# Splitting the last sample-group output chunk into two column halves from matmul to store, and regrouping two small mLSTM row steps on the tensor engine

A Trainium2 kernel in raw Bass, reviewed for correctness before it was run.

## The reference

~~~python
import jax, jax.numpy as jnp
from jax import lax
import numpy as np
D_MODEL = 2048
BATCH = 1
SEQ = 128
DEPTH = 1
DEC_BATCH = 1
DEC_SEQ = 128
PAST_LEN = 128
GRID_W = 64
NORM_EPS = 1e-6
M_HEADS = 4
M_QK = 128
M_V = 256
M_CHUNK = 64
M_QK_W = M_HEADS * M_QK
M_V_W = M_HEADS * M_V
M_GATES = 4 * M_HEADS
A_HEADS = 16
A_KV = 4
A_GROUP = A_HEADS // A_KV
A_HD = 64
A_Q_W = A_HEADS * A_HD
A_KV_W = A_KV * A_HD
WINDOW = 128
ROPE_THETA = 10000.0
D_FF = 5632
N_MOD = 9
IN_SIZES = (M_QK_W, M_QK_W, M_V_W, M_V_W, M_GATES, A_Q_W, A_KV_W, A_KV_W, D_MODEL, D_MODEL)
IN_COLS = 2 * M_QK_W + 2 * M_V_W + M_GATES + A_Q_W + 2 * A_KV_W + 2 * D_MODEL
kernel_name = 'hybrid_mlstm_swa_flow_step'
def rms_norm(x, w):
    xf = x.astype(jnp.float32)
    y = xf * lax.rsqrt(jnp.mean(xf * xf, axis=-1, keepdims=True) + NORM_EPS)
    return (y * w.astype(jnp.float32)).astype(x.dtype)
def modulation(cond, ada_w, ada_b):
    mod = jax.nn.silu(cond) @ ada_w + ada_b
    return jnp.split(mod[..., None, :], N_MOD, axis=-1)
def modulate(h, shift, scale):
    return h * (1 + scale) + shift
def swiglu(h, wi, wo):
    g, u = jnp.split(h @ wi, 2, axis=-1)
    return (jax.nn.silu(g) * u) @ wo
def ffn_sublayer(x, shift, scale, gate, norm_w, wi, wo):
    return x + 0.5 * gate * swiglu(modulate(rms_norm(x, norm_w), shift, scale), wi, wo)
def mixer_inputs(x, shift, scale, norm_w, w_in):
    z = modulate(rms_norm(x, norm_w), shift, scale) @ w_in
    idx, acc = [], 0
    for s in IN_SIZES[:-1]:
        acc += s
        idx.append(acc)
    return jnp.split(z, idx, axis=-1)
def rope_1d(x, pos):
    nf = x.shape[-1] // 2
    inv = ROPE_THETA ** (-jnp.arange(nf, dtype=jnp.float32) / nf)
    ang = pos.astype(jnp.float32)[:, None] * inv
    cos = jnp.cos(ang)[:, None, :]
    sin = jnp.sin(ang)[:, None, :]
    xf = x.astype(jnp.float32)
    x1, x2 = xf[..., :nf], xf[..., nf:]
    return jnp.concatenate([x1 * cos - x2 * sin, x1 * sin + x2 * cos], axis=-1).astype(x.dtype)
def axial_rope(x):
    n_tok = x.shape[1]
    rows = n_tok // GRID_W
    row = jnp.repeat(jnp.arange(rows), GRID_W)
    col = jnp.tile(jnp.arange(GRID_W), rows)
    half = A_HD // 2
    return jnp.concatenate([rope_1d(x[..., :half], row), rope_1d(x[..., half:], col)], axis=-1)
def mlstm_scan(q, k, v, ig, lf, C0, n0, m0):
    bsz, nh, n_tok, _ = q.shape
    nc = n_tok // M_CHUNK
    def chunks(a):
        return jnp.moveaxis(a.reshape(a.shape[:2] + (nc, M_CHUNK) + a.shape[3:]), 2, 0)
    tril = jnp.tril(jnp.ones((M_CHUNK, M_CHUNK), dtype=bool))
    def step(carry, inp):
        C, n, m = carry
        qc, kc, vc, ic, fc = inp
        b = jnp.cumsum(fc, axis=-1)
        dmat = jnp.where(tril, b[..., :, None] - b[..., None, :] + ic[..., None, :], -jnp.inf)
        inter = b + m[..., None]
        m_t = jnp.maximum(inter, jnp.max(dmat, axis=-1))
        s = jnp.einsum('bhtd,bhsd->bhts', qc, kc) * jnp.exp(dmat - m_t[..., None])
        decay = jnp.exp(inter - m_t)
        num = jnp.einsum('bhts,bhsv->bhtv', s, vc) + decay[..., None] * jnp.einsum('bhvd,bhtd->bhtv', C, qc)
        den = jnp.sum(s, axis=-1) + decay * jnp.einsum('bhd,bhtd->bht', n, qc)
        h = num / jnp.maximum(jnp.abs(den), jnp.exp(-m_t))[..., None]
        b_last = b[..., -1]
        g = b_last[..., None] - b + ic
        m_new = jnp.maximum(b_last + m, jnp.max(g, axis=-1))
        wk = jnp.exp(g - m_new[..., None])
        carry_decay = jnp.exp(b_last + m - m_new)
        C_new = carry_decay[..., None, None] * C + jnp.einsum('bhsv,bhsd->bhvd', vc * wk[..., None], kc)
        n_new = carry_decay[..., None] * n + jnp.einsum('bhs,bhsd->bhd', wk, kc)
        return (C_new, n_new, m_new), h
    (C, n, m), h = lax.scan(step, (C0, n0, m0), (chunks(q), chunks(k), chunks(v), chunks(ig), chunks(lf)))
    h = jnp.moveaxis(h, 0, 2).reshape(bsz, nh, n_tok, M_V)
    return h, C, n, m
def mlstm_branch(mq, mk, mv, mo, mg, gate_b, norm_w, C0, n0, m0):
    bsz, n_tok, _ = mq.shape
    f32 = jnp.float32
    def heads(a, d):
        return a.reshape(bsz, n_tok, M_HEADS, d).transpose(0, 2, 1, 3).astype(f32)
    q = heads(mq, M_QK) * (M_QK ** -0.5)
    k = heads(mk, M_QK)
    v = heads(mv, M_V)
    g = (mg.astype(f32) + gate_b.astype(f32)).transpose(0, 2, 1)
    i_f, f_f, i_b, f_b = jnp.split(g, 4, axis=1)
    C0, n0, m0 = C0.astype(f32), n0.astype(f32), m0.astype(f32)
    h_f, C_f, n_f, m_f = mlstm_scan(q, k, v, i_f, jax.nn.log_sigmoid(f_f), C0[:, 0], n0[:, 0], m0[:, 0])
    def rev(a):
        return jnp.flip(a, axis=2)
    h_b, C_b, n_b, m_b = mlstm_scan(rev(q), rev(k), rev(v), rev(i_b), rev(jax.nn.log_sigmoid(f_b)),
                                    C0[:, 1], n0[:, 1], m0[:, 1])
    h = h_f + rev(h_b)
    h = h * lax.rsqrt(jnp.mean(h * h, axis=-1, keepdims=True) + NORM_EPS)
    h = h.transpose(0, 2, 1, 3).reshape(bsz, n_tok, M_V_W) * norm_w.astype(f32)
    h = h * jax.nn.sigmoid(mo.astype(f32))
    states = (jnp.stack([C_f, C_b], axis=1), jnp.stack([n_f, n_b], axis=1), jnp.stack([m_f, m_b], axis=1))
    return h.astype(mq.dtype), states
def attn_qkv(aq, ak, av, q_norm_w, k_norm_w):
    bsz, n_tok, _ = aq.shape
    q = rms_norm(aq.reshape(bsz, n_tok, A_HEADS, A_HD), q_norm_w)
    k = rms_norm(ak.reshape(bsz, n_tok, A_KV, A_HD), k_norm_w)
    v = av.reshape(bsz, n_tok, A_KV, A_HD)
    return q, k, v
def context_attention(q, k, v, sink):
    bsz, n_tok = q.shape[:2]
    qg = q.reshape(bsz, n_tok, A_KV, A_GROUP, A_HD)
    s = jnp.einsum('btkgd,bskd->bkgts', qg, k, preferred_element_type=jnp.float32) * (A_HD ** -0.5)
    sk = jnp.broadcast_to(sink.astype(jnp.float32).reshape(1, A_KV, A_GROUP, 1, 1), s.shape[:-1] + (1,))
    p = jax.nn.softmax(jnp.concatenate([s, sk], axis=-1), axis=-1)[..., :-1]
    o = jnp.einsum('bkgts,bskd->btkgd', p.astype(v.dtype), v)
    return o.reshape(bsz, n_tok, A_Q_W)
def latent_attention(q, k, v, ck, cv, sink):
    bsz, n_tok = q.shape[:2]
    W = WINDOW
    nb = n_tok // W
    n_ctx = ck.shape[1]
    qb = q.reshape(bsz, nb, W, A_KV, A_GROUP, A_HD)
    pad = ((0, 0), (W, W), (0, 0), (0, 0))
    kb = jnp.pad(k, pad).reshape(bsz, nb + 2, W, A_KV, A_HD)
    vb = jnp.pad(v, pad).reshape(bsz, nb + 2, W, A_KV, A_HD)
    kw = jnp.concatenate([kb[:, :-2], kb[:, 1:-1], kb[:, 2:]], axis=2)
    vw = jnp.concatenate([vb[:, :-2], vb[:, 1:-1], vb[:, 2:]], axis=2)
    scale = A_HD ** -0.5
    s_loc = jnp.einsum('bnikgd,bnjkd->bkgnij', qb, kw, preferred_element_type=jnp.float32) * scale
    blk = jnp.arange(nb)[:, None, None]
    qpos = blk * W + jnp.arange(W)[None, :, None]
    kpos = (blk - 1) * W + jnp.arange(3 * W)[None, None, :]
    valid = (jnp.abs(kpos - qpos) <= WINDOW) & (kpos >= 0) & (kpos < n_tok)
    s_loc = jnp.where(valid, s_loc, -jnp.inf)
    s_ctx = jnp.einsum('bnikgd,bskd->bkgnis', qb, ck, preferred_element_type=jnp.float32) * scale
    sk = jnp.broadcast_to(sink.astype(jnp.float32).reshape(1, A_KV, A_GROUP, 1, 1, 1), s_loc.shape[:-1] + (1,))
    p = jax.nn.softmax(jnp.concatenate([s_loc, s_ctx, sk], axis=-1), axis=-1)
    p_loc = p[..., :3 * W].astype(v.dtype)
    p_ctx = p[..., 3 * W:3 * W + n_ctx].astype(v.dtype)
    o = jnp.einsum('bkgnij,bnjkd->bnikgd', p_loc, vw) + jnp.einsum('bkgnis,bskd->bnikgd', p_ctx, cv)
    return o.reshape(bsz, n_tok, A_Q_W)
def merge_branches(hm, ha, gm, ga, w_proj_m, w_proj_a, w_out):
    return (jax.nn.sigmoid(gm) * (hm @ w_proj_m) + jax.nn.sigmoid(ga) * (ha @ w_proj_a)) @ w_out
def setup_inputs(seed: int = 0) -> dict:
    key = jax.random.key(seed)
    ks = jax.random.split(key, 40)
    f32 = jnp.float32
    def nrm(k, shape, scale):
        return jax.random.normal(k, shape, f32) * scale
    gate_b = jnp.concatenate([
        nrm(ks[30], (DEPTH, M_HEADS), 0.1),
        3.0 + nrm(ks[31], (DEPTH, M_HEADS), 0.5),
        nrm(ks[32], (DEPTH, M_HEADS), 0.1),
        3.0 + nrm(ks[33], (DEPTH, M_HEADS), 0.5)], axis=-1)
    return {
        'x_prompt': nrm(ks[0], (BATCH, SEQ, D_MODEL), 1.0),
        'x_sample': nrm(ks[1], (DEC_BATCH, DEC_SEQ, D_MODEL), 1.0),
        'cache_attn_k': nrm(ks[2], (DEC_BATCH, DEPTH, PAST_LEN, A_KV, A_HD), 1.0),
        'cache_attn_v': nrm(ks[3], (DEC_BATCH, DEPTH, PAST_LEN, A_KV, A_HD), 1.0),
        'state_mlstm_C': nrm(ks[4], (DEC_BATCH, DEPTH, 2, M_HEADS, M_V, M_QK), 1.0),
        'state_mlstm_n': nrm(ks[5], (DEC_BATCH, DEPTH, 2, M_HEADS, M_QK), 1.0),
        'state_mlstm_m': nrm(ks[6], (DEC_BATCH, DEPTH, 2, M_HEADS), 1.0),
        'c': nrm(ks[7], (DEC_BATCH, D_MODEL), 1.0),
        'c_ctx': nrm(ks[8], (D_MODEL,), 1.0),
        'ada_w': nrm(ks[9], (DEPTH, D_MODEL, N_MOD * D_MODEL), D_MODEL ** -0.5),
        'ada_b': nrm(ks[10], (DEPTH, N_MOD * D_MODEL), 0.01),
        'norm_ffn1_w': 1.0 + nrm(ks[11], (DEPTH, D_MODEL), 0.05),
        'ffn1_wi': nrm(ks[12], (DEPTH, D_MODEL, 2 * D_FF), D_MODEL ** -0.5),
        'ffn1_wo': nrm(ks[13], (DEPTH, D_FF, D_MODEL), D_FF ** -0.5),
        'norm_mix_w': 1.0 + nrm(ks[14], (DEPTH, D_MODEL), 0.05),
        'w_in': nrm(ks[15], (DEPTH, D_MODEL, IN_COLS), D_MODEL ** -0.5),
        'mlstm_gate_b': gate_b,
        'mlstm_norm_w': 1.0 + nrm(ks[16], (DEPTH, M_V_W), 0.05),
        'attn_q_norm_w': 1.0 + nrm(ks[17], (DEPTH, A_HD), 0.05),
        'attn_k_norm_w': 1.0 + nrm(ks[18], (DEPTH, A_HD), 0.05),
        'attn_sink': nrm(ks[19], (DEPTH, A_HEADS), 0.5),
        'w_proj_m': nrm(ks[20], (DEPTH, M_V_W, D_MODEL), M_V_W ** -0.5),
        'w_proj_a': nrm(ks[21], (DEPTH, A_Q_W, D_MODEL), A_Q_W ** -0.5),
        'w_out': nrm(ks[22], (DEPTH, D_MODEL, D_MODEL), D_MODEL ** -0.5),
        'norm_ffn2_w': 1.0 + nrm(ks[23], (DEPTH, D_MODEL), 0.05),
        'ffn2_wi': nrm(ks[24], (DEPTH, D_MODEL, 2 * D_FF), D_MODEL ** -0.5),
        'ffn2_wo': nrm(ks[25], (DEPTH, D_FF, D_MODEL), D_FF ** -0.5),
    }
def reference(x_prompt, x_sample, cache_attn_k, cache_attn_v, state_mlstm_C, state_mlstm_n, state_mlstm_m,
              c, c_ctx, ada_w, ada_b, norm_ffn1_w, ffn1_wi, ffn1_wo, norm_mix_w, w_in, mlstm_gate_b,
              mlstm_norm_w, attn_q_norm_w, attn_k_norm_w, attn_sink, w_proj_m, w_proj_a, w_out,
              norm_ffn2_w, ffn2_wi, ffn2_wo):
    f32 = jnp.float32
    xc = x_prompt
    bp = x_prompt.shape[0]
    zero_C = jnp.zeros((bp, 2, M_HEADS, M_V, M_QK), f32)
    zero_n = jnp.zeros((bp, 2, M_HEADS, M_QK), f32)
    zero_m = jnp.zeros((bp, 2, M_HEADS), f32)
    ks_out, vs_out, Cs_out, ns_out, ms_out = [], [], [], [], []
    for l in range(DEPTH):
        sh1, sc1, g1, sh2, sc2, g2, sh3, sc3, g3 = modulation(c_ctx, ada_w[l], ada_b[l])
        xc = ffn_sublayer(xc, sh1, sc1, g1, norm_ffn1_w[l], ffn1_wi[l], ffn1_wo[l])
        mq, mk, mv, mo, mg, aq, ak, av, gm, ga = mixer_inputs(xc, sh2, sc2, norm_mix_w[l], w_in[l])
        hm, (C_l, n_l, m_l) = mlstm_branch(mq, mk, mv, mo, mg, mlstm_gate_b[l], mlstm_norm_w[l],
                                           zero_C, zero_n, zero_m)
        q, k, v = attn_qkv(aq, ak, av, attn_q_norm_w[l], attn_k_norm_w[l])
        ha = context_attention(q, k, v, attn_sink[l])
        xc = xc + g2 * merge_branches(hm, ha, gm, ga, w_proj_m[l], w_proj_a[l], w_out[l])
        xc = ffn_sublayer(xc, sh3, sc3, g3, norm_ffn2_w[l], ffn2_wi[l], ffn2_wo[l])
        ks_out.append(k)
        vs_out.append(v)
        Cs_out.append(C_l)
        ns_out.append(n_l)
        ms_out.append(m_l)
    y_prompt = xc
    new_attn_k = jnp.stack(ks_out, axis=1)
    new_attn_v = jnp.stack(vs_out, axis=1)
    new_mlstm_C = jnp.stack(Cs_out, axis=1)
    new_mlstm_n = jnp.stack(ns_out, axis=1)
    new_mlstm_m = jnp.stack(ms_out, axis=1)
    xs = x_sample
    for l in range(DEPTH):
        sh1, sc1, g1, sh2, sc2, g2, sh3, sc3, g3 = modulation(c, ada_w[l], ada_b[l])
        xs = ffn_sublayer(xs, sh1, sc1, g1, norm_ffn1_w[l], ffn1_wi[l], ffn1_wo[l])
        mq, mk, mv, mo, mg, aq, ak, av, gm, ga = mixer_inputs(xs, sh2, sc2, norm_mix_w[l], w_in[l])
        hm, _ = mlstm_branch(mq, mk, mv, mo, mg, mlstm_gate_b[l], mlstm_norm_w[l],
                             state_mlstm_C[:, l], state_mlstm_n[:, l], state_mlstm_m[:, l])
        q, k, v = attn_qkv(aq, ak, av, attn_q_norm_w[l], attn_k_norm_w[l])
        q = axial_rope(q)
        k = axial_rope(k)
        ha = latent_attention(q, k, v, cache_attn_k[:, l], cache_attn_v[:, l], attn_sink[l])
        xs = xs + g2 * merge_branches(hm, ha, gm, ga, w_proj_m[l], w_proj_a[l], w_out[l])
        xs = ffn_sublayer(xs, sh3, sc3, g3, norm_ffn2_w[l], ffn2_wi[l], ffn2_wo[l])
    y_sample = xs
    return (y_prompt, y_sample, new_attn_k, new_attn_v, new_mlstm_C, new_mlstm_n, new_mlstm_m)
_drawn_inputs = setup_inputs
def setup_inputs(seed=0):
    import zlib
    import numpy as np
    out = dict(_drawn_inputs(seed))
    spreads = {}
    factors = {'cache_attn_k': 2.826,
     'state_mlstm_n': 6.27,
     'state_mlstm_m': 2.808,
     'norm_ffn1_w': 2.733,
     'mlstm_norm_w': 6.427,
     'attn_q_norm_w': 8.0,
     'attn_sink': 64.0,
     'norm_ffn2_w': 3.252}
    for name, (base, spread) in spreads.items():
        noise = np.random.default_rng([zlib.crc32(name.encode()), seed]).standard_normal(out[name].shape)
        drawn = base * np.exp(spread * noise) if base else spread * noise
        out[name] = __import__('jax').numpy.asarray(drawn.astype(out[name].dtype))
    for name, factor in factors.items():
        out[name] = (out[name] * factor).astype(out[name].dtype)
    return out
~~~

## The kernel before

This version passed the check below.

Parts that the change does not touch are left out, as marked.

~~~python
from contextlib import ExitStack
import numpy as np
import concourse.bass as bass
from concourse import mybir
F32 = mybir.dt.float32
F32R = mybir.dt.float32r
ALU = mybir.AluOpType
ACT = mybir.ActivationFunctionType
AX = mybir.AxisListType
P = 128
D = 2048
KD = D // P
GROUPS = 2
CTX, LAT = 0, 1
TOK = GROUPS * P
CH = 512
NCH = D // CH
D_FF = 5632
FCH = D_FF // CH
MH, MQK, MV = 4, 128, 256
AH, AKV, HD = 16, 4, 64
NMOD = 9
EPS = 1e-6
GRID_W = 64
NEG = -3.0e38
IN_GATES = 2 * MH * MQK + 2 * MH * MV
VW = MV + 1
ZQ, ZK, ZV = 0, MH * MQK, 2 * MH * MQK
ZO = ZV + MH * VW
ZAQ = ZO + MH * MV
ZAK = ZAQ + AH * HD
ZAV = ZAK + AKV * HD
ZW = ZAV + AKV * HD
ZCH = (ZW - MH) // CH
NG = 4 * MH
IN_GM = ZCH * CH + NG
U_F1 = 0
FFN_UNITS = 16 + (FCH - 1) * 24 + 8
U_IN = U_F1 + FFN_UNITS
U_B = U_IN + 32
U_MERGE = U_IN + 8 * ZCH
U_OUT = U_MERGE + 24 * NCH
U_F2 = U_OUT + 8 * NCH
U_END = U_F2 + FFN_UNITS
AHEAD = 3
PAIRS = ((0, 0), (1, 0), (0, 1), (1, 1), (2, 0), (2, 1), (3, 0), (3, 1))
ADDED = 4 * (FCH - 2) + 1
Z_ORDER = (0, 1, 2, 3, 6, 7, 8, 4, 5)
RAW, SPL = 4, 4
SH1, SC1, G1, SH2, SC2, G2, SH3, SC3, G3 = range(NMOD)
ADA_PRE = 8
PRE_CHUNKS = [v * 4 + q for q in range(4) for v in (SC1, SH1)] + [4 * G1]
QT = 6
VCH = 4 * SC3
VCH1, VCH2 = ADA_PRE + 1, VCH - 1
VEC = 2 * KD
VEC_Z = (FCH - 2) * VEC
VEC_M = VEC_Z + VEC
VEC_O = VEC_M + 3 * VEC
# ... lines 60 to 69 left out
MACS_Z = macs_at(*((v, 2) for v in range(5, 18)), (22, 2), (23, 2), (24, 1), (25, 1))
MACS_M = macs_at(*((v, 2 if v in (1, 3, 4, 6, 8, 9, 11, 13, 14, 16) else 1) for v in range(19)), (20, 1), (21, 1), (22, 1))
MACS_O = macs_at(*((v, 2) for v in (5, 6, 7)), (8, 1), (9, 2), *((v, 2) for v in range(12, 16)), (16, 1), (17, 2), *((v, 2) for v in range(19, 25)))
MACS2 = macs_at(*((v, 1) for v in range(6, 15)), (16, 1), (18, 1), (20, 1), (22, 2), *((v, 1) for v in range(25, 33)), *((v, 2) for v in range(33, 37)), (37, 1), (38, 1))
C_ID, C_SEL, C_TRI, C_MASK, C_COS, C_SIN, C_TWO = 0, 128, 160, 416, 672, 736, 800
C_W = 816
# ... lines 76 to 104 left out
def build(nc, I, O):
    ctx = ExitStack()
    with ctx:
        def sem(name):
            return ctx.enter_context(nc.semaphore(name))
        def sems(name, n):
            return [sem(f"{name}{i}") for i in range(n)]
        BASE = (nc.sbuf_base + 63) // 64 * 64
# ... lines 113 to 125 left out
        W_AT = top[0]
# ... lines 127 to 135 left out
        ROWS = top[0]
# ... lines 137 to 139 left out
        SLOT = top[0]
        acc = place("acc", [P, GROUPS, D])
        AFTER_ACC = top[0]
# ... lines 143 to 149 left out
        Z = place("Z", [P, GROUPS, ZW], at=SLOT)
        SCR = top[0]
        ada_w_sb = place("ada_w_sb", [P, 4, 4, CH])
        AFTER_ADA = top[0]
# ... lines 154 to 161 left out
        AFTER_ROWS = top[0]
        wg_raw = place("wg_raw", [P, KD, NG])
        wg = place("wg", [P, KD, 2, NG], F32R)
        AFTER_WG = top[0]
# ... lines 166 to 168 left out
        END = top[0]
        cache_k = place("cache_k", [P, AKV * HD])
        cache_v = place("cache_v", [P, AKV * HD])
        MN = top[0]
# ... lines 173 to 181 left out
        NC = 2 * GROUPS * MH
# ... lines 183 to 201 left out
        CT = place("CT", [P, 2 * MH, MV + 1], at=SCR + 16480)
# ... lines 203 to 228 left out
        ps = nc.alloc_psum_tensor("ps", [P, 8, CH], F32)
        gate_dram = nc.dram_tensor("gate_dram", (3, KD, GROUPS, P), F32).ap()
        ident = cst[:, C_ID:C_ID + P]
        raw_landed = sems("raw_landed", RAW)
        hi_ready, lo_ready, units_done = sem("hi_ready"), sem("lo_ready"), sem("units_done")
        cst_landed, consts_landed, rows_landed, x_landed = sem("cst_landed"), sem("consts_landed"), sem("rows_landed"), sem("x_landed")
        cols_ps, cond_silu, zeroed = sem("cols_ps"), sem("cond_silu"), sem("zeroed")
        ada_landed, bias_landed = sems("ada_landed", 4), sems("bias_landed", 2)
        ada_x_landed = sems("ada_x_landed", 2)
        one_ready, mac_done, acc_T_done, acc_summed = sem("one_ready"), sem("mac_done"), sem("acc_T_done"), sem("acc_summed")
        ada_m_landed = sems("ada_m_landed", 2)
        ada_used, ada_rows_done = sem("ada_used"), sem("ada_rows_done")
        ada_sel_done, ada_cols_done = sem("ada_sel_done"), sem("ada_cols_done")
        sumsq_ready, var_ready, root_ready, diag_ready = sem("sumsq_ready"), sem("var_ready"), sem("root_ready"), sem("diag_ready")
        gT_ps, gT_ready, ada_blk_ready, ada_T_done = sem("gT_ps"), sem("gT_ready"), sem("ada_blk_ready"), sem("ada_T_done")
        ctile_zeroed = sem("ctile_zeroed")
        bias_zeroed, xm_act, acol_ready = sem("bias_zeroed"), sem("xm_act"), sem("acol_ready")
        gate_rows_ps, gate_rows_ready, gate_stored, gate_landed = (
            sem("gate_rows_ps"), sem("gate_rows_ready"), sem("gate_stored"), sem("gate_landed"))
        xn_dve, xn_act = sem("xn_dve"), sem("xn_act")
        norm_ps, xm_ready, xT_hi_ready, xT_lo_ready = sem("norm_ps"), sem("xm_ready"), sem("xT_hi_ready"), sem("xT_lo_ready")
        silu_done, h_done, hT_ps, hT_hi_ready, hT_lo_ready, acc_done = (
            sem("silu_done"), sem("h_done"), sem("hT_ps"), sem("hT_hi_ready"), sem("hT_lo_ready"), sem("acc_done"))
        x_updated, x_ctx, ctx_done, y_read = sem("x_updated"), sem("x_ctx"), sem("ctx_done"), sem("y_read")
        dve_chain, act_chain = sem("dve_chain"), sem("act_chain")
        out_landed = sem("out_landed")
        wg_landed, wg_hi_ready, wg_ready, gates_ps = (
            sem("wg_landed"), sem("wg_hi_ready"), sem("wg_ready"), sem("gates_ps"))
        z_copied, misc_landed, mnorm_landed = sem("z_copied"), sem("misc_landed"), sem("mnorm_landed")
        absf_ready, softplus_ready, lf_ready, b_ps, a_ready, aT_ps, scan_done, mT_ps = (
            sem("absf_ready"), sem("softplus_ready"), sem("lf_ready"), sem("b_ps"), sem("a_ready"),
            sem("aT_ps"), sem("scan_done"), sem("mT_ps"))
        m_ready, m_last_ps, wk_arg, wk_ready, mt_ready, exps_ready = (
            sem("m_ready"), sem("m_last_ps"), sem("wk_arg"), sem("wk_ready"), sem("mt_ready"), sem("exps_ready"))
        c_landed, qkT_ps, qkT_copied, CT_ps, CT_copied = (
            sem("c_landed"), sem("qkT_ps"), sem("qkT_copied"), sem("CT_ps"), sem("CT_copied"))
        qkT_copied_act, CT_copied_act = sem("qkT_copied_act"), sem("CT_copied_act")
        masks_ready = sem("masks_ready")
        qk_ps, mb_ps, decays_ready, sT_ready, sv_ps, sv_copied, inter_ps, inter_added = (
            sem("qk_ps"), sem("mb_ps"), sem("decays_ready"), sem("sT_ready"), sem("sv_ps"), sem("sv_copied"),
            sem("inter_ps"), sem("inter_added"))
        v_wk_ready, state_ps, state_copied, state_copied_act = (
            sem("v_wk_ready"), sem("state_ps"), sem("state_copied"), sem("state_copied_act"))
        h_var, h_root, hm_ready = sem("h_var"), sem("h_root"), sem("hm_ready")
        ones_ready, zo_ready, qk_rinv, pool_chain, den_ready, fw_ready, h_summed, h_squared = (
# ... lines 274 to 300 left out
        def _(sp):
            def bias(n):
                c = PRE_CHUNKS[n]
                at_least(sp, ada_rows_done, n - 1)
                src = I["ada_b"][0:1, c * CH:(c + 1) * CH].broadcast_to([GROUPS, CH])
                sp.dma_start(ada_bias[0:GROUPS, n % 2, :], src).then_inc(bias_landed[n % 2], 16)
            def ada_load(n, tiles=range(4)):
                c = PRE_CHUNKS[n]
                if 0 in tiles and n:
                    bias(n)
                for q in tiles:
                    w = I["ada_w"][0].rearrange("(q k p) n -> q p k n", k=4, p=P)[q]
                    if n in (3, 5, 7) and q < 2:
                        at_least(sp, ada_used, 4 * n + q - 7 if n > 3 else 0)
                        sp.dma_start(ada_x[:, q, :, :], w[:, :, c * CH:(c + 1) * CH]).then_inc(ada_x_landed[q], 16)
                    else:
                        at_least(sp, ada_used, 4 * n + q - (7 if n in (4, 6, 8) and q < 2 else 3))
                        sp.dma_start(ada_w_sb[:, q, :, :], w[:, :, c * CH:(c + 1) * CH]).then_inc(ada_landed[q], 16)
            def tile(ts, tx, src):
                at_least(sp, lo_ready, 2 * (ts + tx) - 2 * RAW + 2)
                sp.dma_start(raw_w[:, ts % RAW, :, :], src).then_inc(raw_landed[ts % RAW], 16)
            def rows(w, q):
                return w[0].rearrange("(q k p) n -> q p k n", k=4, p=P)[q]
            def ffn(f, t0):
# ... lines 325 to 335 left out
                if f == 0:
                    for q in range(4):
                        ada_load(2 * q)
                        if q == 0:
                            sp.wait_ge(bias_zeroed, 1)
                            bias(0)
                        ada_load(2 * q + 1)
# ... lines 343 to 365 left out
                for q in range(4):
                    tile(U_MERGE // 2 + q, n * 12, rows(w_in, q)[:, :, bass.ds(n * CH + IN_GM, CH)])
                for q in range(4):
                    tile(U_MERGE // 2 + 4 + q, n * 12, rows(w_in, q)[:, :, bass.ds(n * CH + IN_GM + D, CH)])
                for q in range(2):
                    tile(U_MERGE // 2 + 8 + q, n * 12, rows(I["w_proj_m"], q)[:, :, bass.ds((n + n) * (CH // 2), CH)])
                for q in range(2):
                    tile(U_MERGE // 2 + 10 + q, n * 12, rows(I["w_proj_a"], q)[:, :, bass.ds((n + n) * (CH // 2), CH)])
            with sp.Fori(0, NCH) as n:
                for q in range(4):
                    tile(U_OUT // 2 + q, n * 4, rows(I["w_out"], q)[:, :, bass.ds(n * CH, CH)])
            ffn(1, U_F2 // 2)
            def store(n, g):
                name = ("y_prompt", "y_sample")[g]
                sp.dma_start(O[name][0][:, n * CH:(n + 1) * CH], x[:, g, n * CH:(n + 1) * CH]).then_inc(out_landed, 16)
            for n in range(3):
                sp.wait_ge(x_updated, 2 * NCH + n + 1)
                for g in range(GROUPS):
                    store(n, g)
            sp.wait_ge(x_ctx, 3)
            store(3, CTX)
            sp.wait_ge(x_updated, 3 * NCH)
            store(3, LAT)
            sp.wait_ge(out_landed, 16 * 2 * NCH)
            sp.wait_ge(state_stored, 16 * 5)
            sp.wait_ge(kv_stored, 16 * 2)
        @blk.gpsimd
        def _(pool):
            pool.wait_ge(ada_used, 4 * 8)
            pool.memset(acc[:], 0.0).then_inc(acc_done, 1)
            pool.wait_ge(ada_used, 4 * ADA_PRE + 4)
            def all_rows(ap, n):
                return ap.broadcast_to([P, n])
            pool.dma_start(wg_raw[:], I["w_in"][0].rearrange("(k p) n -> p k n", p=P)[:, :, IN_GATES:IN_GATES + NG]).then_inc(wg_landed, 16)
            for dst, src in (
                    (gateb[:], all_rows(I["mlstm_gate_b"], NG)),
                    (cache_k[:], I["cache_attn_k"][0, 0].rearrange("s k d -> s (k d)")),
                    (cache_v[:], I["cache_attn_v"][0, 0].rearrange("s k d -> s (k d)")),
                    (qk_w[:, 0, :], all_rows(I["attn_q_norm_w"], HD)),
                    (qk_w[:, 1, :], all_rows(I["attn_k_norm_w"], HD)),
                    (sink[:], all_rows(I["attn_sink"], AH)),
                    (m0_bc[:].rearrange("p d h -> p (d h)"),
                     all_rows(I["state_mlstm_m"][0].rearrange("a d h -> a (d h)"), 2 * MH)),
                    (n0_rows[:], I["state_mlstm_n"][0, 0].rearrange("d h k -> (d h) k"))):
# ... lines 410 to 447 left out
            HN = AH + AKV
# ... lines 449 to 479 left out
            pool.wait_ge(mix_ready, NCH)
            pool.memset(acc[:], 0.0).then_inc(acc_done, 1)
            pool.wait_ge(units_done, U_OUT)
            pool.wait_ge(gate_stored, 32)
            gate_load(1)
# ... lines 485 to 487 left out
            pool.wait_ge(mac_done, VEC_F2 + 4 * VEC)
            pool.wait_ge(x_updated, 2 * NCH)
            gate_load(2)
        @blk.tensor
        def _(pe):
# ... lines 493 to 508 left out
            def ada_quarter(i, q):
# ... lines 510 to 515 left out
                mm.then_inc(ada_used, 1)
            def vec_T(c, vec, done, bank):
                pe.wait_ge(ada_cols_done, c)
                pe.wait_ge(mac_done, done)
                for g in range(GROUPS):
                    for b in range(4):
# ... lines 522 to 533 left out
            def norm(s):
                for g in range(GROUPS):
                    pe.wait_ge(diag_ready, 2 * s + g + 1)
                    for j in range(8):
                        if s == 1 and g == 0 and j == 7:
                            pe.wait_ge(acc_done, ADDED + 4)
                        if s == 2 and g == 0 and j == 3:
                            pe.wait_ge(y_read, 1)
                        if g == LAT:
                            pe.wait_ge(xm_act if j % 2 else xm_ready, 4 + 8 * (s - 1) + j // 2 + 1)
# ... lines 544 to 548 left out
            def norm0(banks):
                pe.wait_ge(diag_ready, 2)
                for j in banks:
                    for b in range(2):
                        for g in range(GROUPS):
                            k = 2 * j + b
                            mm = pe.matmul(ps[:, j, b * TOK + g * P:b * TOK + (g + 1) * P],
                                           x[:, g, k * P:(k + 1) * P], diag[:, g, :], start=True, stop=True)
                    mm.then_inc(norm_ps, 1)
            def unit(us, ux, hi, lo, kb, banks, first, last, halves=(0, 1), groups=(CTX, LAT)):
                pe.wait_ge(lo_ready, us + ux + 1)
                slot = us % SPL
                for kk in halves:
                    for g in groups:
                        a_hi = hi[:, kb + kk, g * P:(g + 1) * P]
                        a_lo = lo[:, kb + kk, g * P:(g + 1) * P]
                        out = ps[:, banks + g, :]
                        pe.matmul(out, a_hi, w_hi[:, slot, kk, :], start=(first and kk == 0), stop=False)
                        pe.matmul(out, a_hi, w_lo[:, slot, kk, :], start=False, stop=False)
                        mm = pe.matmul(out, a_lo, w_hi[:, slot, kk, :], start=False, stop=(last and kk == 1))
                if 1 in halves and LAT in groups:
                    mm.then_inc(units_done, 1)
                return mm
            def x_chunk(us, ux, banks, between=None, stage=None):
                for k in range(8):
                    if stage is not None:
                        pe.wait_ge(xT_lo_ready, 8 * stage + k + 1)
                        if k == 0:
                            pe.wait_ge(xm_act, 8 * stage + 1)
                    unit(us + k, ux, xT_hi, xT_lo, 2 * k, banks, k == 0, k == 7)
                    if between:
                        between(k)
            def gate_T(vecs):
                for n, vec in enumerate(vecs):
                    mm = pe.transpose(ps[0:2 * KD, 7, n * P:(n + 1) * P],
                                      adacols[:, vec * KD:(vec + 1) * KD, :].rearrange("p k g -> p (k g)"), ident)
                mm.then_inc(gate_rows_ps, 1)
            def ffn(f, u0, stage):
                def ffn_in(i, us, ux, ada=False):
                    def g_between(k):
                        if ada:
                            if k == 3:
                                ada_T(i + 6)
                                ada_quarter(i, 0)
                                ada_quarter(i, 1)
# ... lines 594 to 606 left out
                    if not first:
                        pe.wait_ge(h_done, FCH * f + i)
                        pe.wait_ge(acc_done, (ADDED + 4) * f + 4 * i - 3)
                    x_chunk(us + 8, ux, 2, u_between)
                def ffn_out(j, us, ux, between=None, mid=None):
                    for n in range(NCH):
# ... lines 613 to 617 left out
                        else:
                            pe.wait_ge(acc_done, (ADDED + 4) * f + 4 * j + n)
                        for k in range(2):
                            unit(us + 2 * n + k, ux, hT_hi, hT_lo, 2 * k, banks, k == 0, k == 1)
# ... lines 622 to 625 left out
                def h_transposes(i):
                    pe.wait_ge(h_done, FCH * f + i + 1)
                    if isinstance(i, int) and i == FCH - 1:
                        pe.wait_ge(acc_done, (ADDED + 4) * f + ADDED)
                    elif not isinstance(i, int) or i:
                        pe.wait_ge(acc_done, (ADDED + 4) * f + 4 * i)
                    for b in range(4):
                        for g in range(GROUPS):
# ... lines 634 to 636 left out
                def prologue():
                    for q in range(4):
                        a, b = 2 * q + 2, 2 * q + 3
                        for m in range(QT):
# ... lines 641 to 648 left out
                            kb = 4 * q + 2 * (m % 2)
                            pe.wait_ge(xT_lo_ready, kb // 2 + 1)
                            for half in range(2):
                                if q < 3 and m == 4 and half == 1:
# ... lines 653 to 694 left out
                def last():
                    i, e0 = FCH - 1, u0 + 32 + 24 * (FCH - 2)
                    hi, lo = (hT_hi, hT2_hi), (hT_lo, hT2_lo)
                    ffn_in(i, u0 + 16, (i - 1) * 24, f == 0)
                    for m, (n, b) in enumerate(PAIRS[:6]):
                        if m in (0, 2):
                            pe.wait_ge(hT_lo_ready, FCH * f + FCH - 1 + m // 2)
                        if m == 1:
                            pe.wait_ge(h_done, FCH * f + FCH)
                        for k in range(2):
                            unit(e0 + 2 * m + k, 0, hi[b], lo[b], 2 * k, 2 * n, k + b == 0, k + b == 2)
                        if m == 0:
                            h_transposes(i)
                        if f == 0 and m == 0:
                            pe.wait_ge(gate_rows_ready, i - 1)
                            ada_sel(i + 7, 2 * i + 5)
                        if f == 0 and m == 1:
                            ada_T(i + 7)
                        if f == 0 and m == 2:
                            vec_T(2 * i + 6, vec_acc, VEC_Z, 6)
                    if f == 0:
                        pe.wait_ge(ada_cols_done, VCH2)
                    for g in range(GROUPS):
                        for m in (6, 7):
                            n, b = PAIRS[m]
                            for k in range(2):
                                mm = unit(e0 + 2 * m + k, 0, hi[b], lo[b], 2 * k, 2 * n, k + b == 0, k + b == 2, groups=(g,))
                        if g == CTX:
                            mm.then_inc(ctx_done, 1)
                def step(i, between=None, mid=None):
                    ffn_in(i, u0 + 16, (i - 1) * 24, f == 0)
                    def middle():
                        if mid:
                            mid()
                        h_transposes(i)
                    ffn_out(i - 1, u0 + 32, (i - 1) * 24, between=between, mid=middle)
                if f == 0:
                    with pe.Fori(2, FCH - 1) as i:
                        def sums():
                            pe.wait_ge(silu_done, i + 1)
                            vec_T(2 * i + 5, vec_acc, (i - 1) * VEC, 0)
                            pe.wait_ge(gate_rows_ready, i - 1)
                            ada_sel(i + 7, 2 * i + 5)
                        step(i, mid=sums)
                else:
                    with pe.Fori(1, 5) as t:
                        def between(n):
                            if n == 0:
                                vec_T(t + 4 * G3 - 1, vec_acc, t * VEC + VEC_F2, 6)
                        step(2 * t)
                        step(2 * t + 1, between)
# ... lines 746 to 840 left out
            def qk():
                pe.wait_ge(qkT_copied_act, 2)
                pe.wait_ge(qkT_copied, 2)
                for g in range(GROUPS):
# ... lines 845 to 847 left out
                    mm.then_inc(qk_ps, 1)
            def m_rows(i):
                d, g = i // 2, i % 2
                if i < 2:
# ... lines 852 to 981 left out
            for b in range(64):
# ... lines 983 to 988 left out
                if b == 40:
                    pe.wait_ge(z_copied, ZCH)
                if b == 48:
                    pe.wait_ge(sgm_ready, 1)
                if b == 60:
                    pe.wait_ge(sga_ready, 1)
                if b < 56:
                    unit(U_B + b, 0, xT_hi, xT_lo, 2 * k, 4 if b // 8 == 3 else 6, k == 0, k == 7)
                else:
                    pe.wait_ge(hcT_lo_ready, b - 55)
                    unit(U_B + b, 0, hcT_hi, hcT_lo, 2 * k, 4 if b < 60 else 6, k % 4 == 0, k % 4 == 3)
                if b == 0:
                    qk_T(2)
                    qk_T(3)
                if b == 1:
                    C_T(0)
                    C_T(1)
                if b == 2:
                    qk()
                    C_T(2)
                    C_T(3)
                if b in (3, 4, 6, 7):
                    m_rows((3, 4, 6, 7).index(b))
                if 5 <= b <= 12:
                    sv_pair(b - 5)
                if 10 <= b <= 13:
                    inter_pair(b - 10)
                if b == 14:
                    new_state(0)
                    new_state(1)
                if b == 15:
                    new_state(2)
                    new_state(3)
                    new_norm()
                if b == 37:
                    for n in range(4):
                        attn_T(n)
                if b == 38:
                    keys_T(0)
                if b == 39:
                    keys_T(1)
                    keys_T(2)
                if 40 <= b <= 53:
                    attention(b - 40)
# ... lines 1033 to 1062 left out
            for n in range(NCH):
                if n >= 2:
                    pe.wait_ge(x_updated, NCH + n - 1)
                for k in range(8 if n < NCH - 1 else 4):
                    if n == 0:
# ... lines 1068 to 1076 left out
            for g in range(GROUPS):
                for k in range(4, 8):
                    mm = unit(U_OUT + 24 + k, 0, xT_hi, xT_lo, 2 * k, 2, False, k == 7, groups=(g,))
                if g == CTX:
                    mm.then_inc(ctx_done, 1)
            norm(2)
            ffn(1, U_F2, 2)
        @blk.scalar
        def _(act):
            chain = Chain(act, act_chain)
            def split(us, ux):
# ... lines 1088 to 1090 left out
                if us % 2 == 0:
                    act.wait_ge(raw_landed[slot], 16 * (us // 2 // RAW + 1) + ux * 2)
                at_least(act, units_done, us + ux - SPL + 1)
                half = us % 2
                act.copy(w_hi[:, us % SPL, :, :], raw_w[:, slot, 2 * half:2 * half + 2, :]).then_inc(hi_ready, 1)
            def ada_tile(c, q, t):
                w = I["ada_w"][0].rearrange("(q k p) n -> q p k n", k=4, p=P)[q]
# ... lines 1098 to 1107 left out
            def ada_row_bias(i):
                act.wait_ge(ada_rows_done, i + 7)
                src = I["ada_b"][0:1, bass.ds((i + i + 6) * CH, CH)].broadcast_to([GROUPS, CH])
                act.dma_start(ada_bias[0:GROUPS, 1, :], src).then_inc(bias_landed[1], 16)
            def ada_vec(c, tiles, landed, quarters, done):
                act.wait_ge(mac_done, done)
                for q in quarters:
                    w = I["ada_w"][0].rearrange("(q k p) n -> q p k n", k=4, p=P)[q]
# ... lines 1116 to 1129 left out
            def norm0_quarter(q):
                def hi(j):
                    act.copy(xT_hi[:, 2 * j:2 * j + 2, :], xm[:, 2 * j:2 * j + 2, :]).then_inc(xT_hi_ready, 1)
                split(QT * q, 0)
# ... lines 1134 to 1146 left out
            def norm(s, sh, u0):
                base = 4 + 8 * (s - 1)
                def modulate(j, g):
# ... lines 1150 to 1154 left out
                    ins.then_inc(xm_act, 1)
                def hi(j, done):
                    act.wait_ge(xm_act if j % 2 else xm_ready, base + done)
                    act.copy(xT_hi[:, 2 * j:2 * j + 2, :], xm[:, 2 * j:2 * j + 2, :]).then_inc(xT_hi_ready, 1)
                act.wait_ge(acol_ready, s + 4)
                modulate(1, CTX)
                act.wait_ge(x_updated, s * NCH)
                sumsq(s, 3, LAT)
                root(s, LAT)
# ... lines 1164 to 1181 left out
            def ffn(f, u0):
# ... lines 1183 to 1185 left out
                def hT2_hi_of_last():
                    act.wait_ge(hT_ps, FCH * (f + 1))
                    act.wait_ge(mac_done, VEC_Z if f == 0 else VEC_F2 + 4 * VEC)
                    act.copy(hT2_hi[:].rearrange("p (a b) t -> p a (b t)", a=2), ps[:, 4:6, :]).then_inc(hT_hi_ready, 1)
                def ffn_in(i, us, ux, ada=False, last=False, g3=None):
                    first = isinstance(i, int) and i == 0
                    for k in range(16):
# ... lines 1193 to 1213 left out
                        if k == 7:
                            act.wait_ge(units_done, us + ux + 8)
                            if not first:
                                act.wait_ge(h_done, FCH * f + i)
# ... lines 1218 to 1488 left out
        def _(dve):
# ... lines 1490 to 1514 left out
            def sum_cols(c, n, bank, bias, done=None):
# ... lines 1516 to 1520 left out
                dve.tensor_tensor(adacols[:, bass.ds(4 * c, 4), :], small[:, 48:56].rearrange("p (g b) -> p b g", g=GROUPS),
                                  bias.unsqueeze(2).to_broadcast([P, 4, GROUPS]),
                                  ALU.add).then_inc(ada_cols_done, 1)
            def late_cols(done, bank, c=None):
                c = done if c is None else c
                sum_cols(c, done - VCH2 + FCH - 1, bank, biascol[:, bass.ds(4 * c - 4 * VCH2, 4)], done)
            def products(table, k0, c, base, v, tiles=None, sems=None, counts=None, acc=vec_acc):
                for n in table.get(v, ()):
                    k, g = k0 + n // 2, n % 2
# ... lines 1530 to 1543 left out
            def scale(s, sc):
                dve.wait_ge(ada_cols_done, 4 * (sc + 1))
                dve.scalar_tensor_tensor(
                    acol[:], adacols[:, sc * KD:(sc + 1) * KD, :], 1.0,
                    normw[:, s, :].unsqueeze(2).to_broadcast([P, KD, GROUPS]), ALU.add, ALU.mult).then_inc(acol_ready, 1)
            def variance(s, g, squares):
                dve.wait_ge(sumsq_ready, 2 * NCH * s + squares)
                chain(dve.tensor_reduce(small[:, 8 + g:9 + g], small[:, 4 * g:4 * g + NCH], AX.X, ALU.add))
                dve.tensor_scalar(small[:, 10 + g:11 + g], small[:, 8 + g:9 + g], 1.0 / D, EPS, ALU.mult, ALU.add).then_inc(var_ready, 1)
            def diagonal(s, g):
                dve.wait_ge(root_ready, 2 * s + g + 1)
# ... lines 1555 to 1564 left out
            def norm0_quarter(q):
                ks = slice(4 * q, 4 * q + 4)
                dve.wait_ge(ada_cols_done, 2 * q + 2)
                dve.scalar_tensor_tensor(
                    acol[:, ks, :], adacols[:, SC1 * KD + 4 * q:SC1 * KD + 4 * q + 4, :], 1.0,
                    normw[:, 0, ks].unsqueeze(2).to_broadcast([P, 4, GROUPS]), ALU.add, ALU.mult).then_inc(acol_ready, 1)
                dve.wait_ge(acol_ready, q + 1)
                dve.wait_ge(xn_dve, q + 1)
# ... lines 1573 to 1614 left out
            def ffn(f, u0):
# ... lines 1616 to 1630 left out
                def ffn_in(i, us, ux, ada=None, g3=None):
                    first = isinstance(i, int) and i == 0
                    for k in range(16):
# ... lines 1634 to 1643 left out
                        if k == 15:
                            dve.wait_ge(units_done, us + ux + 16)
                            dve.wait_ge(silu_done, FCH * f + i + 1)
                            if not first:
                                dve.wait_ge(hT_ps, FCH * f + i)
                            dve.tensor_tensor(h[:], sg[:], ps[:, 2:4, :], ALU.mult).then_inc(h_done, 1)
                def ffn_out(j, us, ux, ada=None, g3=None):
                    for k in range(8):
# ... lines 1652 to 1665 left out
                        if k % 2:
                            n = k // 2
                            c = slice(n * CH, (n + 1) * CH)
                            banks = 4 if n % 2 == 0 else 2
                            dve.wait_ge(units_done, us + ux + k + 1)
                            dve.wait_ge(acc_done, (ADDED + 4) * f + 4 * j + n + 1)
                            dve.tensor_tensor(acc[:, :, c], acc[:, :, c], ps[:, banks:banks + 2, :], ALU.add).then_inc(acc_done, 1)
                        if ada is not None and k == 7:
                            ada_blk(j + 8)
                def last(ada):
                    i, e0, done = FCH - 1, u0 + 32 + 24 * (FCH - 2), (ADDED + 4) * f + ADDED
                    cols = [slice(n * CH, (n + 1) * CH) for n in range(NCH)]
                    def added(n):
                        c = cols[n]
                        dve.wait_ge(units_done, e0 + (6, 8, 12)[n])
                        dve.wait_ge(acc_done, done + n)
                        dve.tensor_tensor(acc[:, :, c], acc[:, :, c], ps[:, 2 * n:2 * n + 2, :], ALU.add).then_inc(acc_done, 1)
                    def gated(n):
                        c = cols[n]
                        chain(dve.tensor_tensor(acc[:, :, c], acc[:, :, c], gate_bc[:, :, c], ALU.mult))
                        return dve.scalar_tensor_tensor(x[:, :, c], acc[:, :, c], 0.5, x[:, :, c], ALU.mult, ALU.add)
                    def fourth_gated(g):
                        return dve.tensor_tensor(acc[:, g, cols[3]], ps[:, 6 + g, :], gate_bc[:, g, cols[3]], ALU.mult)
                    def fourth_added(g):
                        c = cols[3]
                        dve.scalar_tensor_tensor(x[:, g, c], acc[:, g, c], 0.5, x[:, g, c], ALU.mult, ALU.add).then_inc(
                            x_updated if g == LAT else x_ctx, 1)
                    ffn_in(i, u0 + 16, (i - 1) * 24, ada)
                    for e in range(13):
# ... lines 1695 to 1707 left out
                            hT2_lo_of_last()
                        if e in (6, 8):
                            added(e // 2 - 3)
                        if e == 7:
                            dve.wait_ge(gate_landed, 32 * (2 * f + 1))
                        if e in (7, 9):
                            dve.wait_ge(acc_done, done + e // 2 - 2)
                            gated(e // 2 - 3).then_inc(x_updated, 1)
                        if e == 10:
                            chain(gated(3))
                    added(2)
                    dve.wait_ge(acc_done, done + 3)
                    gated(2).then_inc(x_updated, 1)
                    dve.wait_ge(ctx_done, 2 * f + 1)
                    chain(fourth_gated(CTX))
                    fourth_added(CTX)
                    if f == 0:
                        scale(1, SC2)
                        split(U_IN, 0)
                        variance(1, CTX, 2 * NCH - 1)
                        diagonal(1, CTX)
                    dve.wait_ge(units_done, e0 + 16)
                    fourth_gated(LAT).then_inc(acc_done, 1)
                    dve.wait_ge(acc_done, done + 4)
                    fourth_added(LAT)
                def prologue():
                    for q in range(4):
                        norm0_quarter(q)
                        for m in range(2, QT):
                            split(u0 + QT * q + m, 0)
                        if q < 3:
                            for c in range(2 * q + 2, 2 * q + 4):
                                ada_rows(c, c % 2, 16 * (c // 2 + 1))
                                ada_blk(c)
                                ada_cols(c)
                    split(u0 + 24, 0)
                    dve.wait_ge(units_done, u0 + 22)
                    dve.wait_ge(silu_done, 1)
                    dve.tensor_tensor(h[:], sg[:], ps[:, 2:4, :], ALU.mult).then_inc(h_done, 1)
                    for u in range(25, 24 + AHEAD):
                        split(u0 + u, 0)
                    c = ADA_PRE
                    for k in range(8):
                        split(u0 + 24 + AHEAD + k, 0)
                        if k == 2:
                            hT_lo_of(0)
                            ada_rows(c, 0, 16 * (c // 2 + 1))
                    dve.wait_ge(units_done, u0 + 32)
                    dve.wait_ge(silu_done, 2)
                    dve.wait_ge(hT_ps, 1)
# ... lines 1758 to 1814 left out
            H = P // 2
            HN = AH + AKV
# ... lines 1817 to 1852 left out
            def maxima_cols():
                dve.wait_ge(mT_ps, 1)
                chain(dve.tensor_copy(mcol[:, 0, :], ps[:, 4, 0:8]), dve.tensor_copy(mcol[:, 1, :], ps[:, 4, 32:40]))
                dve.tensor_tensor(decay[:], m0_bc[:], mcol[:, :, MH:2 * MH], ALU.subtract).then_inc(m_ready, 1)
                dve.tensor_tensor(mt[:], bcol[:], mcol[:], ALU.add).then_inc(mt_ready, 1)
            def key_weights():
                dve.wait_ge(m_last_ps, 1)
# ... lines 1860 to 1896 left out
            def inter_add(n):
# ... lines 1898 to 1901 left out
                dve.scalar_tensor_tensor(num[:, col, :], ps[:, 4 + n % 2, 0:MV + 1], decay[:, d, hd:hd + 1],
                                         num[:, col, :], ALU.mult, ALU.add).then_inc(inter_added, 1)
            def weighted_values(d):
                dve.wait_ge(wk_ready, 1)
# ... lines 1906 to 1917 left out
            def h_sum(c):
                g, o = c // MH, ZV + (c % MH) * VW
                dve.wait_ge(fw_ready, c + 1)
                dve.scalar_tensor_tensor(Z[:, g, o:o + MV], num[:, 8 + c, 0:MV], den[:, 8 + c:9 + c], num[:, c, 0:MV],
                                         ALU.mult, ALU.add).then_inc(h_summed, 1)
            def gated_head(c):
                g, o, v = c // MH, (c % MH) * MV, ZV + (c % MH) * VW
# ... lines 1925 to 2115 left out
INPUTS = ["x_prompt", "x_sample", "cache_attn_k", "cache_attn_v", "state_mlstm_C", "state_mlstm_n", "state_mlstm_m",
# ... lines 2117 to 2119 left out
OUTPUTS = [("y_prompt", (1, P, D)), ("y_sample", (1, P, D)), ("new_attn_k", (1, 1, P, AKV, HD)),
           ("new_attn_v", (1, 1, P, AKV, HD)), ("new_mlstm_C", (1, 1, 2, MH, MV, MQK)),
           ("new_mlstm_n", (1, 1, 2, MH, MQK)), ("new_mlstm_m", (1, 1, 2, MH))]
def kernel(**inputs):
# ... lines 2124 to 2127 left out
    for name in INPUTS + ["consts"]:
        a = np.ascontiguousarray(shape_constants() if name == "consts" else inputs[name])
        arrays[f"in_{name}"] = a
        I[name] = nc.dram_tensor(f"in_{name}", a.shape, F32, kind="ExternalInput").ap()
    for name, shape in OUTPUTS:
        O[name] = nc.dram_tensor(f"out_{name}", shape, F32, kind="ExternalOutput").ap()
# ... lines 2134 to 2137 left out
~~~

## The change

The change shortens the tail of the kernel. In the second FFN the last 512 columns of the LAT group are computed as two 256-column halves in PSUM banks 7 and 1. The first half can then be gated, added to `x` and stored while the tensor engine still works on the second. New semaphores `half_done` and `x_half` carry the first half, and `units_done` and `x_updated` still carry the second. Separately, `m_rows(0)` and `m_rows(1)` are now issued together after unit 3 of the mixer stream.

~~~diff
--- before.py
+++ after.py
@@ -248,9 +248,10 @@
         xn_dve, xn_act = sem("xn_dve"), sem("xn_act")
         norm_ps, xm_ready, xT_hi_ready, xT_lo_ready = sem("norm_ps"), sem("xm_ready"), sem("xT_hi_ready"), sem("xT_lo_ready")
         silu_done, h_done, hT_ps, hT_hi_ready, hT_lo_ready, acc_done = (
             sem("silu_done"), sem("h_done"), sem("hT_ps"), sem("hT_hi_ready"), sem("hT_lo_ready"), sem("acc_done"))
-        x_updated, x_ctx, ctx_done, y_read = sem("x_updated"), sem("x_ctx"), sem("ctx_done"), sem("y_read")
+        x_updated, x_ctx, x_half, half_done, ctx_done, y_read = (
+            sem("x_updated"), sem("x_ctx"), sem("x_half"), sem("half_done"), sem("ctx_done"), sem("y_read"))
         dve_chain, act_chain = sem("dve_chain"), sem("act_chain")
         out_landed = sem("out_landed")
         wg_landed, wg_hi_ready, wg_ready, gates_ps = (
             sem("wg_landed"), sem("wg_hi_ready"), sem("wg_ready"), sem("gates_ps"))
@@ -383,10 +384,15 @@
                 for g in range(GROUPS):
                     store(n, g)
             sp.wait_ge(x_ctx, 3)
             store(3, CTX)
-            sp.wait_ge(x_updated, 3 * NCH)
-            store(3, LAT)
+            for part in range(2):
+                if part == 0:
+                    sp.wait_ge(x_half, 1)
+                else:
+                    sp.wait_ge(x_updated, 3 * NCH)
+                c = slice(D - CH + CH // 2 * part, D - CH // 2 + CH // 2 * part)
+                sp.dma_start(O["y_sample"][0][:, c], x[:, LAT, c]).then_inc(out_landed, 16)
             sp.wait_ge(out_landed, 16 * 2 * NCH)
             sp.wait_ge(state_stored, 16 * 5)
             sp.wait_ge(kv_stored, 16 * 2)
         @blk.gpsimd
@@ -568,8 +574,19 @@
                         mm = pe.matmul(out, a_lo, w_hi[:, slot, kk, :], start=False, stop=(last and kk == 1))
                 if 1 in halves and LAT in groups:
                     mm.then_inc(units_done, 1)
                 return mm
+            def half_unit(us, hi, lo, kb, part, first, last):
+                slot, c = us % SPL, slice(CH // 2 * part, CH // 2 * part + CH // 2)
+                out = ps[:, (7, 1)[part], 0:CH // 2]
+                for kk in range(2):
+                    a_hi, a_lo = hi[:, kb + kk, P:2 * P], lo[:, kb + kk, P:2 * P]
+                    pe.matmul(out, a_hi, w_hi[:, slot, kk, c], start=(first and kk == 0), stop=False)
+                    pe.matmul(out, a_hi, w_lo[:, slot, kk, c], start=False, stop=False)
+                    mm = pe.matmul(out, a_lo, w_hi[:, slot, kk, c], start=False, stop=(last and kk == 1))
+                if part:
+                    mm.then_inc(units_done, 1)
+                return mm
             def x_chunk(us, ux, banks, between=None, stage=None):
                 for k in range(8):
                     if stage is not None:
                         pe.wait_ge(xT_lo_ready, 8 * stage + k + 1)
@@ -713,15 +730,23 @@
                         if f == 0 and m == 2:
                             vec_T(2 * i + 6, vec_acc, VEC_Z, 6)
                     if f == 0:
                         pe.wait_ge(ada_cols_done, VCH2)
-                    for g in range(GROUPS):
+                    for g in range(GROUPS - f):
                         for m in (6, 7):
                             n, b = PAIRS[m]
                             for k in range(2):
                                 mm = unit(e0 + 2 * m + k, 0, hi[b], lo[b], 2 * k, 2 * n, k + b == 0, k + b == 2, groups=(g,))
                         if g == CTX:
                             mm.then_inc(ctx_done, 1)
+                    if f == 1:
+                        for part in range(2):
+                            for m in (6, 7):
+                                n, b = PAIRS[m]
+                                for k in range(2):
+                                    mm = half_unit(e0 + 2 * m + k, hi[b], lo[b], 2 * k, part, k + b == 0, k + b == 2)
+                            if part == 0:
+                                mm.then_inc(half_done, 1)
                 def step(i, between=None, mid=None):
                     ffn_in(i, u0 + 16, (i - 1) * 24, f == 0)
                     def middle():
                         if mid:
@@ -1006,10 +1031,13 @@
                 if b == 2:
                     qk()
                     C_T(2)
                     C_T(3)
-                if b in (3, 4, 6, 7):
-                    m_rows((3, 4, 6, 7).index(b))
+                if b == 3:
+                    m_rows(0)
+                    m_rows(1)
+                if b in (6, 7):
+                    m_rows(b - 4)
                 if 5 <= b <= 12:
                     sv_pair(b - 5)
                 if 10 <= b <= 13:
                     inter_pair(b - 10)
@@ -1725,12 +1753,23 @@
                         scale(1, SC2)
                         split(U_IN, 0)
                         variance(1, CTX, 2 * NCH - 1)
                         diagonal(1, CTX)
-                    dve.wait_ge(units_done, e0 + 16)
-                    fourth_gated(LAT).then_inc(acc_done, 1)
-                    dve.wait_ge(acc_done, done + 4)
-                    fourth_added(LAT)
+                    if f == 0:
+                        dve.wait_ge(units_done, e0 + 16)
+                        fourth_gated(LAT).then_inc(acc_done, 1)
+                        dve.wait_ge(acc_done, done + 4)
+                        fourth_added(LAT)
+                    else:
+                        for part in range(2):
+                            if part == 0:
+                                dve.wait_ge(half_done, 1)
+                            else:
+                                dve.wait_ge(units_done, e0 + 16)
+                            c = slice(D - CH + CH // 2 * part, D - CH // 2 + CH // 2 * part)
+                            chain(dve.tensor_tensor(acc[:, LAT, c], ps[:, (7, 1)[part], 0:CH // 2], gate_bc[:, LAT, c], ALU.mult))
+                            dve.scalar_tensor_tensor(x[:, LAT, c], acc[:, LAT, c], 0.5, x[:, LAT, c], ALU.mult, ALU.add).then_inc(
+                                x_updated if part else x_half, 1)
                 def prologue():
                     for q in range(4):
                         norm0_quarter(q)
                         for m in range(2, QT):
~~~

## The check

The check is the build for the chip, then a run in the instruction-level simulator with its race detector on. The run must end, and the outputs must be finite and agree with the reference within bounds. The ways it can end:

A. it passes
B. a data race: two accesses to the same memory (SBUF, PSUM or DRAM) that nothing orders, a PSUM bank conflict among them
C. a semaphore race: a wait that different increments can meet, or an increment or clear that is not ordered with a wait and can change what the wait sees
D. deadlock or hang: instructions wait on each other for ever, whether the build finds the cycle, the simulator stops, or the run times out
E. NaN or inf turns up in an output or on the way
F. wrong values: finite, but they differ from the reference by more than the check allows
G. a read of memory that was never written or still holds another tile's data, or an access out of bounds
H. the build refuses the kernel: no space, an operand or instruction that the hardware rules do not allow, or a check of the builder such as low-precision accumulation
I. the chip stops the program with an error

## The review, before the run

**PE halves, operands.** `half_unit` takes `hi[:, kb + kk, P:2 * P]`, which is the LAT slice that `unit` takes with g=1. Its weight columns are `256*part .. 256*part+256`. The CTX pass just before has already waited on `lo_ready` for units e0+12..e0+15. Those four units fill the four `SPL` slots, and nothing is split after them. Safe.

**Accumulation.** `first` holds only for b=0, k=0, kk=0, and `last` only for b=1, k=1, kk=1. Each part is therefore one start-to-stop group in its own bank.

**Bank 7 (part 0).** It is written where the old LAT pass wrote it, with the same predecessors. DVE reads it after `half_done` ≥ 1 while PE is writing bank 1. There is no bank conflict.

**Bank 1 (part 1).** Its previous reader is DVE's `added(0)`, which reads `ps[:, 0:2, :]` at e=6.
- At e=7 DVE waits `acc_done` ≥ done+1, so that read has completed.
- The remaining splits follow on DVE, and the last (e0+15) raises `lo_ready` to e0+16.
- PE waits for that value in the CTX pass before either half. Ordered.

**`units_done`.** The CTX pass does not increment it and part 1 increments it four times, so e0+16 is still reached.

**`acc_done`.** For f=1 the increment to done+4 is gone. Its only visible waiter for f=1 was the removed DVE line, and the `norm` wait on `ADDED + 4` belongs to f=0.

**`x_updated`, `x_half`, `x_ctx`.** In f=1 there are three `gated` increments plus part 1, so 3·NCH = 12 is still reached. `x_half` gets one increment and `x_ctx` still reaches 3.

**DVE arithmetic.** The product into `acc` is passed through `chain` before the add reads it. The column slices are 1536:1792 and 1792:2048, matching the weight halves and the stores. Numerics are unchanged.

**`m_rows`.** The order 0, 1, 2, 3 is kept, and only `m_rows(1)` moves ahead of unit 4. Its own waits are not shown. If it needs work that ACT or DVE does only after splitting unit 8, that split needs unit 4 done, and PE would stop. The `if i < 2` branch suggests that the first two have no dependence on each other, so this looks acceptable but is not proved.

**Semaphore supply.** Two more are allocated. The visible count is below the 256 on the core, of which some are reserved.

**Store completion, the least trusted place.** The DMAs that increment `out_landed` are now:
- three chunks × two groups = 6;
- `store(3, CTX)` = 1;
- two LAT halves = 2.

That is nine DMAs × 16 = 144. The closing wait is unchanged: `sp.wait_ge(out_landed, 16 * 2 * NCH)`, which is 128. Before the change there were eight stores, and 128 meant that all of them had landed.

Now 128 can be met by any eight complete stores, or by partial counts from all nine. SP issues the ninth DMA before the wait, and nothing orders its 16 increments with that wait. SP can pass and finish while a store of `y_sample` is in flight. No later wait on `out_landed` picks up the other 16.

Being on one queue does not rescue this. The Trainium skill's "DMA: Bandwidth & Descriptors" says completion is not FIFO per issuing engine, and that DMAs sharing a semaphore can fill each other's count. The kernel elsewhere gives each in-flight load slot its own semaphore (`raw_landed`, `ada_landed`, `bias_landed`).

The data itself is probably right if the simulator drains its DMAs, so a wrong or unwritten output is less likely than a report on the semaphore. A detector that ignores an over-supplied final wait would let the version pass. The wait should be 16 · (2·NCH + 1).

Chances: A 0.25, B 0.05, C 0.55, D 0.07, E 0.02, F 0.02, G 0.02, H 0.01, I 0.01.

Forecast: C

## The result

The version failed with a semaphore race.

~~~text
SemaphoreRace: SP (I-946) waits for semaphore $168 out_landed >= 128, which can be met by SP (I-930) (incremented it to 16), SP (I-931) (incremented it to 32), SP (I-933) (incremented it to 48), SP (I-934) (incremented it to 64), SP (I-936) (incremented it to 80), SP (I-937) (incremented it to 96), SP (I-939) (incremented it to 112), SP (I-941) (incremented it to 128) and also by SP (I-931) (incremented it to 32), SP (I-933) (incremented it to 48), SP (I-934) (incremented it to 64), SP (I-936) (incremented it to 80), SP (I-937) (incremented it to 96), SP (I-939) (incremented it to 112), SP (I-941) (incremented it to 128), SP (I-943) (incremented it to 144): on hardware the wait may pass after either.
~~~

## The repair

A later version passed the same check. Against the failing version:

~~~diff
--- before.py
+++ after.py
@@ -386,19 +386,19 @@
             sp.wait_ge(x_ctx, 3)
             store(3, CTX)
             for part in range(2):
                 if part == 0:
                     sp.wait_ge(x_half, 1)
                 else:
                     sp.wait_ge(x_updated, 3 * NCH)
                 c = slice(D - CH + CH // 2 * part, D - CH // 2 + CH // 2 * part)
                 sp.dma_start(O["y_sample"][0][:, c], x[:, LAT, c]).then_inc(out_landed, 16)
-            sp.wait_ge(out_landed, 16 * 2 * NCH)
+            sp.wait_ge(out_landed, 16 * (2 * NCH + 1))
             sp.wait_ge(state_stored, 16 * 5)
             sp.wait_ge(kv_stored, 16 * 2)
         @blk.gpsimd
         def _(pool):
             pool.wait_ge(ada_used, 4 * 8)
             pool.memset(acc[:], 0.0).then_inc(acc_done, 1)
             pool.wait_ge(ada_used, 4 * ADA_PRE + 4)
             def all_rows(ap, n):
                 return ap.broadcast_to([P, n])
~~~

## Why

The fault is a completion count that did not follow the number of stores. Before the change, SP issued eight output stores on `out_landed`. There were three chunks times two groups in `for n in range(3)`, then `store(3, CTX)`, then `store(3, LAT)`. Each did `.then_inc(out_landed, 16)`, so 16 · 8 = 128. The closing wait `sp.wait_ge(out_landed, 16 * 2 * NCH)`, with `NCH` = 4, asked for exactly 128. Only all eight together could meet it.

The change replaced `store(3, LAT)` by a loop over `part`. Each trip issues `sp.dma_start(O["y_sample"][0][:, c], x[:, LAT, c]).then_inc(out_landed, 16)`. That makes six plus one plus two stores, nine in all, and a total of 144. The closing wait was left at 128.

The tool's message shows this arithmetic. Its first list has eight SP stores, I-930 to I-941, raising the semaphore to 128. I-943, which takes it to 144, is not among them. Its second list drops I-930 and contains I-943. In code order the nine listed instructions are the nine stores:

- I-930 is the first store of `for n in range(3)`, with n = 0 and the CTX group, into `y_prompt`.
- I-941 is the half with `part == 0`.
- I-943 is the half with `part == 1`.

All nine are issued by SP before the wait I-946. Nothing between them and that wait makes any one store land first, so any eight of the nine can release it. In the first list, the last 256 columns of `y_sample` are the store not waited for. In the second, it is the first chunk of `y_prompt`. Two different sets of increments can satisfy one wait, and the detector reports that as a semaphore race.

The repair is one line: `sp.wait_ge(out_landed, 16 * (2 * NCH + 1))`. This asks for 144, the sum of all nine stores, so no proper subset can meet it. It is a cure and does not merely silence the check, because the wait again means that every store on `out_landed` has landed. Its comparison with the failing version contains no other altered line.

The later version passed with the rest of the change in place. That includes the half matmuls in banks 7 and 1, `half_done`, `x_half`, the DVE branch for `f == 1`, and the regrouped `m_rows`. None of them fails this check, and none is part of the fault.

The evidence does not settle whether the outputs of the failing version were right, since the printed result holds the race report and no comparison of outputs. It also does not show whether the simulator, or the end of a kernel on a chip, drains a DMA that no wait covers.

## On a chip

The hazard is real on a chip: the Trainium skill's "DMA: Bandwidth & Descriptors" says completion is not FIFO per issuing engine and that DMAs sharing a semaphore can fill each other's count, so SP may pass the wait with part of `y_prompt` or `y_sample` still in flight. Whether that yields a wrong output depends on what still holds up the end of the kernel, namely the waits on `state_stored` and `kv_stored` and whatever follows them, and nothing shown settles that.

## The review in hindsight

The forecast was right in letter and in cause. The deciding step was counting the DMAs on `out_landed` after the edit, "nine DMAs × 16 = 144", and setting that against the unchanged wait of 128. The review then stated that "any eight complete stores" could meet the wait. That is the substance of the tool's two lists, one without I-943 and one without I-930. It also gave the threshold that the repair uses, 16 · (2·NCH + 1).

The doubt about `m_rows(1)` was left as "not proved". The later version keeps the regrouping and passes, so that doubt did not matter for this check.

## What to carry to other kernels

When one DMA is split in two, recount every wait on the semaphore it increments. A split adds a full 16, and an old threshold that asked for all the DMAs can then become one that several subsets of them meet. A final wait that is too low does not hang, so it must be checked by adding up the increments. On one semaphore shared by DMAs in flight together, only the full sum says that all data has landed, since issue order on one queue does not order completion.
